# A change to a kernel

A Trainium2 kernel in raw Bass. Each change is traced through the code before it is run; then its result is given, and at the end why.

## The inputs

From the reference program:

~~~python
D_MODEL = 1024
BATCH = 1
SEQ = 1024
DEPTH = 1
DEC_BATCH = 8
DEC_SEQ = 4
PAST_LEN = 256
PAGE_SIZE = 128
H_M = 4
DH_M = 128
W_M = H_M * DH_M
CHUNK = 64
F_BIAS_LO = 3.0
F_BIAS_HI = 6.0
H_D = 4
DQK_D = 64
DV_D = 2 * DQK_D
W_D = H_D * DV_D
Q_BLOCK = 128
D_FF = 2816
CONV_W = 3
EPS = 1e-6
IN_SIZES = (W_M, W_M, W_M, W_M, 2 * H_M, H_D * 2 * DQK_D, H_D * 2 * DQK_D, W_D, D_MODEL, D_MODEL)
D_IN = 4 * W_M + 2 * H_M + 2 * H_D * 2 * DQK_D + W_D + 2 * D_MODEL
kernel_name = 'hybrid_mlstm_diffattn_convffn_step'
~~~

The reference program's inputs, by name, type and shape:

~~~text
x_prompt: float32 [1, 1024, 1024]
x_sample: float32 [8, 4, 1024]
c_prompt: float32 [1, 1024]
c_sample: float32 [8, 1024]
cache_k: float32 [1, 20, 128, 4, 128]
cache_v: float32 [1, 20, 128, 4, 128]
page_table: int32 [8, 2]
state_C: float32 [1, 8, 4, 128, 128]
state_n: float32 [1, 8, 4, 128]
state_m: float32 [1, 8, 4]
state_conv: float32 [1, 8, 2, 2816]
w_ada: float32 [1, 1024, 6144]
b_ada: float32 [1, 6144]
g_pre_mix: float32 [1, 1024]
g_post_mix: float32 [1, 1024]
w_in: float32 [1, 1024, 5640]
b_if: float32 [1, 8]
g_mlstm: float32 [1, 512]
lambda_q1: float32 [1, 64]
lambda_k1: float32 [1, 64]
lambda_q2: float32 [1, 64]
lambda_k2: float32 [1, 64]
g_diff: float32 [1, 512]
w_proj_m: float32 [1, 512, 1024]
w_proj_d: float32 [1, 512, 1024]
w_out: float32 [1, 1024, 1024]
g_pre_ffn: float32 [1, 1024]
g_post_ffn: float32 [1, 1024]
w_up: float32 [1, 1024, 5632]
conv_w: float32 [1, 3, 2816]
conv_b: float32 [1, 2816]
w_down: float32 [1, 2816, 1024]
~~~

## The kernel

This version passes the check below. Parts that the changes do not touch are left out, as marked.

~~~python
import math
from contextlib import ExitStack
import concourse.bass as bass
from concourse import mybir
from concourse.alu_op_type import AluOpType as ALU
ACT = mybir.ActivationFunctionType
F32 = mybir.dt.float32
F32R = mybir.dt.float32r
I32 = mybir.dt.int32
AX_X = mybir.AxisListType.X
P = 128
D_MODEL, SEQ, DEC_B, DEC_T, PAST, PAGE = 1024, 1024, 8, 4, 256, 128
# ... lines 13 to 28 left out
ADA_CHUNKS = 6 * D_MODEL // NC_
# ... lines 30 to 40 left out
def build(nc, ins, outs):
    I, O = ins, outs
# ... lines 43 to 67 left out
    ps = base.enter_context(nc.psum_tensor("ps", [P, 8, 512], F32))
# ... lines 69 to 92 left out
    tile_done = sem("tile_done")
# ... lines 94 to 119 left out
    def gemm_tile(pe, slot, kt, cols, j, a_hi, a_lo, bank, rows_ready=None, first=1):
# ... lines 121 to 134 left out
    def all_ended(engine, ended, own):
        for n, x in enumerate(ended):
            if n != own:
                engine.wait_ge(x, 1)
    first_ended = [sem(f"first_ended_{e}") for e in ("sp", "act", "dve", "pe", "pool")]
    decode_ended = [sem(f"decode_ended_{e}") for e in ("sp", "act", "dve", "pe", "pool")]
    recurrence_ended = [sem(f"recurrence_ended_{e}") for e in ("sp", "act", "dve", "pe", "pool")]
    mix_ended = [sem(f"mix_ended_{e}") for e in ("sp", "act", "dve", "pe", "pool")]
# ... lines 143 to 160 left out
    s_grow = early("s_grow")
# ... lines 162 to 204 left out
    with ExitStack() as scope:
# ... lines 206 to 269 left out
        FIRST = 8
        PAIRS, LATER = ADA_CHUNKS // 2, FIRST // 2
        def pair_in(s):
            return LATER + s if 0 <= s < PAIRS - LATER else None
        def gate_in(s):
            return s - 2 if 0 <= s - 2 < PAIRS - LATER else None
# ... lines 276 to 280 left out
        def first_pool(pool):
# ... lines 282 to 354 left out
            pool.drain().then_inc(first_ended[4], 1)
        def first_sp(sp):
# ... lines 357 to 382 left out
            def gate_store(g):
                sp.wait_ge(s_grow, g + 1)
# ... lines 385 to 393 left out
            sp.wait_ge(s_ada, PAIRS)
# ... lines 395 to 404 left out
            sp.wait_ge(s_ada, PAIRS)
# ... lines 406 to 414 left out
            sp.drain().then_inc(first_ended[0], 1)
        def first_act(act):
# ... lines 417 to 439 left out
            def gate_rows(g):
# ... lines 441 to 443 left out
                act.activation(gate_row[:, g % 4, :], ps[0:TOK_C, BT, BG_:BG_ + NC_], ACT.Copy).then_inc(s_grow, 1)
# ... lines 445 to 512 left out
            act.drain().then_inc(first_ended[1], 1)
        def first_dve(dve):
# ... lines 515 to 539 left out
            def condition_cols(p):
                g = p - LATER
# ... lines 542 to 698 left out
            dve.drain().then_inc(first_ended[2], 1)
        def first_pe(pe):
# ... lines 701 to 726 left out
            def condition_tr(p):
# ... lines 728 to 730 left out
                if p == LATER:
                    pe.wait_ge(s_vect, 6)
                if p > LATER:
                    pe.wait_ge(s_grow, p - LATER)
# ... lines 735 to 738 left out
            def gate_tr(g):
                pe.wait_ge(s_adat, 4 * (LATER + g + 1))
                if g:
                    pe.wait_ge(s_grow, g)
# ... lines 743 to 765 left out
                    if k == KT - 1:
                        mm.then_inc(tile_done, 1)
            x_tr(0)
            x_tr(1)
            pe.wait_ge(s_vl, 16 * len(VECS))
            pe.wait_ge(s_ct, 2)
            pe.transpose(ps[:, BA, NC_:NC_ + NVEC], vec_rows[:], ident[0:NVEC, 0:NVEC]).then_inc(s_vecp, 1)
            x_tr(2)
            x_tr(3)
            x_tr(4)
            x_tr(5)
            x_tr(6)
            pe.wait_ge(s_vect, 5)
            pe.wait_ge(s_sel, 3)
            condition(0)
            x_tr(7)
            condition_tr(0)
            x_tr(8)
            for half in range(2):
                pe.wait_ge(s_xe[half], NTT)
            pe.wait_ge(w_hi_first, 1)
            pe.wait_ge(s_ahi, 1)
            for j in range(2):
                first_products(0, 0, j)
            pe.wait_ge(w_lo_first, 1)
            for j in range(2):
                first_products(0, 2, j)
            condition(1)
            pe.wait_ge(s_alo, 1)
            for j in range(2):
                first_products(0, 1, j)
            condition_tr(1)
            first_tiles(1)
            condition(2)
            pe.wait_ge(w_lo_ready, 1)
            first_tiles(2)
            condition_tr(2)
            condition(3)
            first_tiles(3)
            condition_tr(3)
            for k in range(4, KT):
                first_tiles(k)
            pe.wait_ge(s_adat, 4 * LATER)
            pe.wait_ge(s_lam, 7)
            pe.wait_ge(s_czero, 2)
            pe.matmul(ps[:, BT, 500:501], ones[0:1, :], lam_e[:, 0:1], start=True, stop=True).then_inc(s_vecp, 1)
            pe.wait_ge(s_iflo, 2)
            pe.wait_ge(z_evac[0], 1)
            factors = [(k, a) for k in range(KT) for a in (acts_hi, acts_lo)]
            for m, (k, a) in enumerate(factors):
                for b in range(NTB):
                    mm = pe.matmul(ps[:, b, 0:TB], if_w[:, k, :], a[:, k, b * TB:(b + 1) * TB],
                                   start=(m == 0), stop=(m == len(factors) - 1))
            mm.then_inc(s_ifmm, 1)
            slot(0)
            def last_tile(c):
                w = [x[:, c % 2, :].rearrange("p (k n) -> p k n", k=KT) for x in (w_hi, w_lo)]
                order = products(KT)
                for b in range(NTB):
                    for n, (k, wi, ai) in enumerate(order):
                        mm = pe.matmul(ps[:, 3 + b, 0:TB], w[wi][:, k, P:2 * P], (acts_hi, acts_lo)[ai][:, k, b * TB:(b + 1) * TB],
                                       start=(n == 0), stop=(n == len(order) - 1))
                    mm.then_inc(z_block if b < NTB - 1 else tile_done, 1)
            for c in range(1, IN_CHUNKS):
                pe.wait_ge(w_lo_ready, c + 1)
                for j in range(2):
                    if c == 1 and j == 0:
                        pe.wait_ge(s_ifev, 4)
                    pe.wait_ge(z_evac[j], c)
                    if (c, j) == (IN_CHUNKS - 1, 1):
                        pe.wait_ge(s_ffl, 48)
                        pe.wait_ge(s_arow, PAIRS)
                        for k in range(FT // 2):
                            tr = pe.transpose(ps[:, BA, 40 * k:40 * (k + 1)], conv_rows[:, k * P:(k + 1) * P], ident[0:40, 0:40])
                        tr.then_inc(s_conv_tr, 1)
                        last_tile(c)
# ... lines 842 to 847 stand in the diff
    MZ_TILES = M_CHUNKS * PER_CHUNK
    GATE0 = MZ0 + M_CHUNKS
    UNITS = H * NCH
    HALVES = 2 * MZ_TILES // UNITS
    SPLIT_EVERY = UNITS // M_CHUNKS
    tr_full = sem("tr_full")
    tr_free = sem("tr_free")
    kv_stored = sem("kv_stored")
    a_scores = sem("a_scores")
    a_max_ = sem("a_max")
    a_exp = sem("a_exp")
    a_coef = sem("a_coef")
    a_diff = sem("a_diff")
    a_pv = sem("a_pv")
    a_out = sem("a_out")
    a_sq = sem("a_sq")
    a_ms = sem("a_ms")
    o_rstd = sem("o_rstd")
    o_norm = sem("o_norm")
    o_tr = sem("o_tr")
    o_cols = sem("o_cols")
    o_cols_2 = sem("o_cols_act")
    o_stored = sem("o_stored")
    n_rows = sem("n_rows")
    n_rows_t = sem("n_rows_t")
    mz_evac = sem("mz_evac")
    mz_stored = [sem("mz_stored0"), sem("mz_stored1")]
    SCALE_D = DQK ** -0.5
    SCALE_M = DH ** -0.5
    PV1 = DH + 1
    FILLS_KV = 4
    def fills_before(u):
        return sum((v % NCH + 4) // 4 for v in range(u)) + FILLS_KV * min(u // NCH + 1, H)
    with ExitStack() as scope:
        cur[0] = scope
        z_d1 = [sb(f"z_d{x}1", [P, SEQ]) for x in "qkv"]
        assert nc.sbuf_base == w_ada_at + 12 * SEQ
        sb("z_d0_home", [P, 3 * SEQ])
        zq, zk, zv = ([z_d0[n], z_d1[n]] for n in range(3))
        k_tok = sb("k_tok", [P, NCH, P])
        cols = sb("cols", [P, SEQ])
        v_tok = sb("v_tok", [P, NCH, P])
        E_ = sb("e_maps", [P, 2, 2, SEQ])
        p_t = sb("p_t", [P, NCH, P])
        a_stat = sb("stat", [P, 2, 8])
        mix = sb("mix", [P, 2, NCH, DH])
        ssq = sb("ssq", [P, 2, 2, NCH])
        sqj = sb("sqj", [P, P], mybir.dt.bfloat16)
        row_in = sb("row_in", [H * NCH, 5, P])
        out_z = sb("out_z", [P, 2, TB])
        BS, BO, BTR, BZ = 0, 4, 5, 7
        def z_row(t):
            n = t // NTB
            return Z_MQ + n if n < 3 * H else Z_MO + n - 3 * H
        def tiles_before(u):
            return HALVES * u // 2
        with nc.Block() as block:
            @block.sync
            def _(sp):
                first_sp(sp)
                all_ended(sp, first_ended, 0)
                def load_head(h):
                    for dst, z in ((zq, Z_DQ), (zk, Z_DK), (zv, Z_DV)):
                        sp.dma_start(dst[h % 2][:], ZT[z + h, :, 0:SEQ]).then_inc(d_loaded[h % 2], 16)
                def z_store(t):
                    sp.wait_ge(mz_evac, t + 1)
                    sp.dma_start(ZT[z_row(t), :, t % NTB * TB:(t % NTB + 1) * TB], out_z[:, t % 2, :])\
                        .then_inc(mz_stored[t % 2], 16)
                load_chunk(sp, 0, w_cols(I["w_in"][0], 2 * NC_), KT, MZ0 + 1)
                sp.wait_ge(s_rst, 96)
                sp.dma_start(row_in[:], ROWS.rearrange("q h (c t) -> (h c) q t", c=NCH)).then_inc(n_rows, 16)
                sp.dma_start(decay_p[:], ENDS[3].unsqueeze(0).broadcast_to((P, H * NCH))).then_inc(n_rows, 16)
                for u in range(UNITS):
                    h, i = u // NCH, u % NCH
                    if u == 1:
                        sp.wait_ge(z_late, 16)
# ... lines 924 to 949 left out
            def _(pool):
                first_pool(pool)
                all_ended(pool, first_ended, 4)
# ... lines 953 to 957 left out
            def _(act):
                first_act(act)
                all_ended(act, first_ended, 1)
# ... lines 961 to 1001 left out
                        z_out(t)
                    if u:
                        act.wait_ge(a_pv, u)
                    for n in range((i + 4) // 4):
                        cnt = min(4, i + 1 - 4 * n)
                        fill(f + n, p_t[:, 4 * n:4 * n + cnt, :], cnt)
                    if u % 2 == 0:
                        z_out(t)
                    if u:
                        square(u - 1)
                    if u % SPLIT_EVERY == 1:
                        n = MZ0 + u // SPLIT_EVERY + 1
                        split_hi(act, n % 2, loads_of(n), TILEM + PER_CHUNK * (u // SPLIT_EVERY))
                square(UNITS - 1)
                z_out(MZ_TILES - 1)
                act.wait_ge(n_rows_t, 1)
                act.activation(rows_t[:], ps[:, BZ, 0:5 * H * NCH].rearrange("p (q r) -> p q r", q=5), ACT.Copy).then_inc(n_rows_t, 1)
                act.wait_ge(o_tr, 2 * H)
                act.wait_ge(o_stored, 16 * (H - 1))
                act.activation(cols[:, 512:SEQ], ps[:, BTR + 1, :], ACT.Copy, scale=gain_t[:, 2 * H - 1:2 * H]).then_inc(o_cols_2, 1)
            @block.vector
            def _(dve):
                first_dve(dve)
                all_ended(dve, first_ended, 2)
                def out_rows(u):
                    dve.wait_ge(a_pv, u + 1)
                    dve.tensor_scalar(mix[:, u // NCH % 2, u % NCH, :], ps[:, BO, 0:DH], a_stat[:, u % 2, 2:3], None, ALU.mult).then_inc(a_out, 1)
                def norm(h):
                    dve.wait_ge(a_sq, NCH * (h + 1))
                    q = ssq[:, h % 2]
                    dve.tensor_scalar(q[:, 0, :], q[:, 0, :], 1.0 / DH, EPS, ALU.mult, ALU.add).then_inc(a_ms, 1)
                    dve.wait_ge(o_rstd, h + 1)
                    for part in ([slice(0, NCH)] if h < H - 1 else [slice(0, 4), slice(4, NCH)]):
                        dve.tensor_tensor(mix[:, h % 2, part], mix[:, h % 2, part], q[:, 1, part].unsqueeze(2).broadcast_to(
                            (P, part.stop - part.start, DH)), ALU.mult).then_inc(o_norm, 1)
                def out_cols(h):
                    for hf in range(2 if h < H - 1 else 1):
                        dve.wait_ge(o_tr, 2 * h + hf + 1)
                        if h:
                            dve.wait_ge(o_stored, 16 * h)
                        dve.tensor_scalar(cols[:, 512 * hf:512 * hf + 512], ps[:, BTR + hf, :], gain_t[:, H + h:H + h + 1], None, ALU.mult)\
                            .then_inc(o_cols, 1)
                for u in range(UNITS):
                    h, i = u // NCH, u % NCH
                    keys = (i + 1) * P
                    st_, E = a_stat[:, u % 2], E_[:, u % 2]
                    sc = ps[:, BS:BS + 4, :].rearrange("p (m b) n -> p m (b n)", m=2)
                    diag = sc[:, :, i * P:keys]
                    dve.wait_ge(a_scores, u + 1)
                    dve.tensor_tensor(diag, diag, mask_q[:].unsqueeze(1).broadcast_to((P, 2, P)), ALU.add).then_inc(a_max_, 1)
                    dve.wait_ge(a_max_, 3 * u + 1)
                    dve.tensor_reduce(st_[:, 4:6], sc[:, :, 0:keys], AX_X, ALU.max).then_inc(a_max_, 1)
                    dve.wait_ge(a_max_, 3 * u + 2)
                    dve.tensor_scalar(st_[:, 4:6], st_[:, 4:6], -SCALE_D, None, ALU.mult).then_inc(a_max_, 1)
                    if u:
                        out_rows(u - 1)
                    if h and i == 2:
                        out_cols(h - 1)
                    dve.wait_ge(a_exp, 2 * u + 2)
                    dve.reciprocal(st_[:, 2:4], st_[:, 0:2]).then_inc(a_coef, 1)
                    dve.wait_ge(a_coef, 2 * u + 1)
                    dve.scalar_tensor_tensor(out=st_[:, 6:7], in0=st_[:, 3:4], scalar=neg_lam[:],
                                             in1=st_[:, 0:1], op0=ALU.mult, op1=ALU.mult).then_inc(a_coef, 1)
                    dve.wait_ge(a_coef, 2 * u + 2)
                    dve.scalar_tensor_tensor(out=E[:, 0, 0:keys], in0=E[:, 1, 0:keys], scalar=st_[:, 6:7],
                                             in1=E[:, 0, 0:keys], op0=ALU.mult, op1=ALU.add).then_inc(a_diff, 1)
                    if u % SPLIT_EVERY == 2:
                        n = MZ0 + u // SPLIT_EVERY + 1
                        split_lo(dve, n % 2, n + 1)
                    if h and i == 1:
                        norm(h - 1)
                out_rows(UNITS - 1)
                norm(H - 1)
                dve.wait_ge(n_rows_t, 2)
                dve.tensor_scalar(rows_t[:, Q_WEND, :], rows_t[:, Q_WEND, :], SCALE_M, None, ALU.mult).then_inc(n_rows_t, 1)
                out_cols(H - 1)
# ... lines 1078 to 1084 stand in the diff
                    for n, b in enumerate(blocks):
                        tr = pe.transpose(ps[:, BTR + f % 2, n * P:(n + 1) * P], b, ident[:])
                    tr.then_inc(tr_full, 1)
                def out_tr(h, f):
                    pe.wait_ge(o_norm, h + 1)
                    pe.wait_ge(tr_free, f)
                    for hf in range(2):
                        if h == H - 1:
                            pe.wait_ge(o_norm, h + hf + 1)
                        for c in range(4):
                            tr = pe.transpose(ps[:, BTR + hf, c * P:(c + 1) * P], mix[:, h % 2, 4 * hf + c, :], ident[:])
                        tr.then_inc(o_tr, 1)
                def scores(u):
                    h, i = u // NCH, u % NCH
                    if i == 0:
                        pe.wait_ge(d_loaded[h % 2], 48 * (h // 2 + 1))
                    if u:
                        pe.wait_ge(a_exp, 2 * u)
                    keys = (i + 1) * P
                    for k0 in range(0, keys, 512):
                        k1 = min(keys, k0 + 512)
                        for m in range(2):
                            mm = pe.matmul(ps[:, BS + 2 * m + k0 // 512, 0:k1 - k0],
                                           zq[h % 2][m * DQK:(m + 1) * DQK, i * P:(i + 1) * P],
                                           zk[h % 2][m * DQK:(m + 1) * DQK, k0:k1], start=True, stop=True)
                    mm.then_inc(a_scores, 1)
                def z_half(n):
                    t, hf = n // 2, n % 2
                    c, j, b = t // PER_CHUNK, t // NTB % 2, t % NTB
                    if n % (2 * PER_CHUNK) == 0:
                        pe.wait_ge(w_lo_ready, MZ0 + c + 1)
                    if hf == 0 and t:
                        pe.wait_ge(mz_evac, t)
                    w = [x[:, c % 2, :].rearrange("p (k n) -> p k n", k=KT) for x in (w_hi, w_lo)]
                    order = products(KT)
                    for m in range(len(order) // 2 * hf, len(order) // 2 * (hf + 1)):
                        k, wi, ai = order[m]
                        mm = pe.matmul(ps[:, BZ, 0:TB], w[wi][:, k, j * P:(j + 1) * P],
                                       (acts_hi, acts_lo)[ai][:, k, b * TB:(b + 1) * TB],
                                       start=(m == 0), stop=(m == len(order) - 1))
                    if hf:
                        mm.then_inc(tile_done, 1)
                z_half(0)
                z_half(1)
                scores(0)
                for u in range(UNITS):
                    h, i = u // NCH, u % NCH
                    f = fills_before(u)
                    if i == 0:
                        for n in range(FILLS_KV):
                            src = (zv, zk)[n // 2][h % 2]
                            fill(f - FILLS_KV + n, [src[:, (4 * (n % 2) + c) * P:(4 * (n % 2) + c + 1) * P] for c in range(4)])
                    if h and i == 2:
                        out_tr(h - 1, f)
                    if u + 1 < UNITS:
                        scores(u + 1)
                    if u:
                        z_half(HALVES * u)
                    pe.wait_ge(a_diff, u + 1)
                    if h and i == 2:
                        pe.wait_ge(o_cols, 2 * h)
                    for n in range((i + 4) // 4):
                        fill(f + n, [E_[:, u % 2, 0, c * P:(c + 1) * P] for c in range(4 * n, min(4 * n + 4, i + 1))])
                    if u:
                        z_half(HALVES * u + 1)
                    pe.wait_ge(tr_free, f + (i + 4) // 4)
                    if u:
                        pe.wait_ge(a_out, u)
                    for c in range(i + 1):
                        mm = pe.matmul(ps[:, BO, 0:DH], p_t[:, c, :], v_tok[:, c, :], start=(c == 0), stop=(c == i))
                    mm.then_inc(a_pv, 1)
                    z_half(HALVES * u + 2)
                pe.wait_ge(n_rows, 32)
                pe.wait_ge(mz_evac, MZ_TILES)
                for q in range(5):
                    tr = pe.transpose(ps[:, BZ, q * 32:(q + 1) * 32], row_in[:, q, :], ident[0:32, 0:32])
                tr.then_inc(n_rows_t, 1)
                out_tr(H - 1, fills_before(UNITS))
    B8 = range(DEC_B)
    HALF_B = DEC_B // 2
    PE_STEPS = (["tok", "s_m", "num1"] + [("kt", 0)] + [x for b in B8[1:] for x in (("sc", b - 1), ("kt", b))] + [("sc", DEC_B - 1)]
                + ["pt", "pv", "o_cols", ("ct", 0)] + [x for b in B8[1:] for x in (("ct", b), ("cq", b - 1))] + [("cq", DEC_B - 1)]
                + ["n_new", ("cu", 0), "h_cols", ("cu", 1)])
    ACT_STEPS = (["tok_k", "tok_v", "tok_mk", "tok_mv", "tok_q", "o_gate", "d"] + [("kt", b) for b in B8]
                 + ["exp0", "exp1", "ptn", "sq"] + [("ct", b) for b in B8] + ["sq_h"])
    DVE_STEPS = (["one", "q_pad", "mq_pad", "negg", "wm", "w", "num1", "nq", "nqs", "nqi"]
                 + ["max", "nmax", "rsum", "coef", "diff", "at", "o_r", "o_ms", "o_nrm", "kw"] + [("hd", h) for h in range(H)]
                 + ["num", "den", "abs", "max_h", "rec", "h"] + [("ca", b, h) for b in range(HALF_B) for h in range(H)]
                 + ["ms", "hn"] + [("nn", h) for h in range(H)] + [("hm", h) for h in range(H)]
                 + [("ca", b, h) for b in range(HALF_B, DEC_B) for h in range(H)])
    POOL_STEPS = ["at0", "q0", "mq0", "pow_o", "pow_h"]
    d_small, d_norm = sem("d_small"), sem("d_norm")
    d_zs = sem("d_zs")
    d_tables = sem("d_tables")
    d_kl = [sem("d_kl0"), sem("d_kl1")]
    d_vl = sem("d_vl")
    d_c = sem("d_c")
    d_st, d_late = sem("d_stored"), sem("d_stored_late")
    pes, acs, dvs, pos = (Steps("d_pe", PE_STEPS), Steps("d_act", ACT_STEPS), Steps("d_dve", DVE_STEPS),
                          Steps("d_pool", POOL_STEPS))
    TILEG = TILEM + MZ_TILES
    GATE_TILES = GATE_CHUNKS * PER_CHUNK
    DEC_TILES = GATE_TILES // 2
    AT_TOK = 3
    AT_K = [4 + b for b in range(DEC_B)] + [12]
    AT_PT, AT_PV, AT_O = 13, 14, 15
    AT_C = [16 + b // 2 for b in range(DEC_B)]
    AT_CU, AT_H, AT_CU2 = 20, 22, 23
    PROJ0, TILE4 = GATE0 + GATE_CHUNKS, TILEG + GATE_TILES
    BG = 6
    gate_evac = sem("gate_evac")
    GB = 3
    gate_stored = [sem(f"gate_stored{i}") for i in range(GB)]
    NEWC = NPG * PAGE
    NK = NEWC + TS
    def counted(part, first=0):
        at_ = [first]
        def until(n):
            for t in range(at_[0], n):
                part(t)
            at_[0] = max(at_[0], n)
        return until
    def behind(t):
# ... lines 1208 to 1244 left out
    with ExitStack() as scope:
# ... lines 1246 to 1294 left out
        def decode_sp(sp):
# ... lines 1296 to 1336 left out
            sp.drain().then_inc(decode_ended[0], 1)
        def decode_pool(pool):
# ... lines 1339 to 1345 left out
            pool.drain().then_inc(decode_ended[4], 1)
        def decode_act(act):
# ... lines 1348 to 1404 left out
            act.drain().then_inc(decode_ended[1], 1)
        def decode_dve(dve):
# ... lines 1407 to 1505 left out
            dve.drain().then_inc(decode_ended[2], 1)
        def decode_pe(pe):
# ... lines 1508 to 1624 left out
            pe.drain().then_inc(decode_ended[3], 1)
# ... lines 1626 to 1660 left out
    with ExitStack() as scope:
# ... lines 1662 to 1689 left out
        def recurrence_sp(sp):
            all_ended(sp, decode_ended, 0)
# ... lines 1692 to 1716 left out
        def recurrence_pool(pool):
            all_ended(pool, decode_ended, 4)
# ... lines 1719 to 1740 left out
        def recurrence_act(act):
            all_ended(act, decode_ended, 1)
# ... lines 1743 to 1801 left out
        def recurrence_dve(dve):
            all_ended(dve, decode_ended, 2)
            ndv.done(dve.memset(v_1[:, :, :, DH:PV1], 1.0), "ones")
            def k_weighted(c):
                npe.wait(dve, ("kT", c))
                if c >= 2:
                    npe.wait(dve, ("cu", c - 2))
                ndv.done(dve.tensor_tensor(k_w[:, c % 2], bank4(BK), over(col(Q_WEND, c), P), ALU.mult), ("kw", c))
            def weights(c):
                npe.wait(dve, ("s", c))
                nac.wait(dve, ("d", c))
                if c >= 2:
                    npe.wait(dve, ("num", c - 2))
                ndv.done(dve.scalar_tensor_tensor(out=flat(w_t[:, c % 2]), in0=ps[:, BSC, :], scalar=SCALE_M,
                                                  in1=flat(g_ch[:, c % LS]), op0=ALU.mult, op1=ALU.mult), ("w", c))
            def out_gains(h):
                nac.wait(dve, ("mo", h))
                ndv.done(dve.tensor_scalar(mo_g[:, h], mo_g[:, h], gain_t[:, h:h + 1], None, ALU.mult), ("mog", h))
            def out_cols(c):
                npe.wait(dve, ("o_tr", c))
                ndv.wait(dve, ("mog", H - 1))
                own = mo_g[:, :, c * P:(c + 1) * P]
                ndv.done(dve.tensor_tensor(own, bank4(BOUT), own, ALU.mult), ("cols", c))
            def gates(t):
                if behind(t) is not None:
                    split_lo(dve, behind(t) % 2, behind(t) + 1)
            until = counted(gates, DEC_TILES + 1)
            until(M_TILE0)
            k_weighted(0)
            weights(0)
            until(M_TILE0 + 1)
            for c in CH:
                s = c % 2
                if c + 1 < NCH:
                    k_weighted(c + 1)
                npe.wait(dve, ("cu", c))
                if c:
                    npo.wait(dve, ("cd", c))
                    ndv.done(dve.tensor_tensor(by_pair(c_st[:, 1 - s]), by_pair(c_dec[:]), pair_banks(BC, PV1), ALU.add), ("st", c))
                else:
                    ndv.done(dve.tensor_copy(by_pair(c_st[:, 1 - s]), pair_banks(BC, PV1)), ("st", c))
                q = den[:, s]
                dn = ps[:, BN:BN + 2, 0:2 * PV1].rearrange("p g (h v) -> p g h v", h=2)[:, :, :, DH]
                if c >= 2:
                    ndv.wait(dve, ("hn", c - 2))
                    npe.wait(dve, ("o_tr", c - 2))
                ndv.done(dve.tensor_scalar(q[:, 0, :].rearrange("p (g h) -> p g h", g=2), dn, -1.0, None, ALU.mult), ("neg", c))
                ndv.wait(dve, ("neg", c))
                ndv.done(dve.tensor_tensor(q[:, 0, :].rearrange("p (g h) -> p g h", g=2), dn,
                                           q[:, 0, :].rearrange("p (g h) -> p g h", g=2), ALU.max), ("abs", c))
                ndv.wait(dve, ("abs", c))
                ndv.done(dve.tensor_tensor(q[:, 0, :], q[:, 0, :], col(Q_EMT, c), ALU.max), ("floor", c))
                ndv.wait(dve, ("floor", c))
                ndv.done(dve.reciprocal(q[:, 1, :], q[:, 0, :]), ("rec", c))
                ndv.wait(dve, ("rec", c))
                ndv.done(dve.tensor_tensor(by_pair(mix_t[:, s]), pair_banks(BN, DH),
                                           by_pair(over(q[:, 1, :], DH)), ALU.mult), ("h", c))
                if c + 1 < NCH:
                    weights(c + 1)
                if c:
                    out_cols(c - 1)
                else:
                    out_gains(0)
                    out_gains(1)
                nac.wait(dve, ("sq", c))
                ndv.done(dve.reduce_sum(q[:, 2, :], sq_junk[:], AX_X), ("ssum", c))
                ndv.wait(dve, ("ssum", c))
                ndv.done(dve.tensor_scalar(q[:, 2, :], q[:, 2, :], 1.0 / DH, EPS, ALU.mult, ALU.add), ("ms", c))
                npo.wait(dve, ("pow", c))
                ndv.done(dve.tensor_tensor(mix_t[:, s], mix_t[:, s], over(q[:, 3, :], DH), ALU.mult), ("hn", c))
                if c == 0:
                    out_gains(2)
                    out_gains(3)
                until(AT_NEXT[c] + 1)
            out_cols(NCH - 1)
            until(GATE_TILES + 1)
            for k in range(EARLY_HEADS):
                dve.wait_ge(early_hi, k + 1)
                dve.tensor_tensor(acts_lo[:, k, 0:OWN], branch[:, k, 0:OWN], acts_hi[:, k, 0:OWN].bitcast(F32), ALU.subtract)\
# ... lines 1881 to 1887 stand in the diff
                if c:
                    ndv.wait(pe, ("kw", c - 1))
                for h in range(H):
                    tr = pe.transpose(ps[:, BK, h * P:(h + 1) * P], mk[:, s, h], ident[:])
                npe.done(tr, ("kT", c))
                if c:
                    nac.wait(pe, ("v", c - 1))
                if c >= 3:
                    ndv.wait(pe, ("cols", c - 3))
                for h in range(H):
                    tr = pe.transpose(ps[:, BV, h * P:(h + 1) * P], mv[:, s, h], ident[:])
                npe.done(tr, ("vT", c))
                if c:
                    ndv.wait(pe, ("w", c - 1))
                for h in range(H):
                    mm = pe.matmul(ps[:, BSC, h * P:(h + 1) * P], mk[:, s, h], mq[:, s, h], start=True, stop=True)
                npe.done(mm, ("s", c))
            def out_tr(c):
                ndv.wait(pe, ("hn", c))
                nac.wait(pe, ("v", min(c + 2, NCH - 1)))
                if c:
                    ndv.wait(pe, ("cols", c - 1))
                for h in range(H):
                    tr = pe.transpose(ps[:, BOUT, h * P:(h + 1) * P], mix_t[:, c % 2, h], ident[:])
                npe.done(tr, ("o_tr", c))
            def pair(b, h):
                return ps[:, b + h // 2, h % 2 * PV1:h % 2 * PV1 + PV1]
            def gates(t):
                pe.wait_ge(gate_evac, t)
                gate_tile(pe, t, BGATE)
            until = counted(gates, DEC_TILES)
            until(M_TILE0 - 1)
            prepare(0)
            until(M_TILE0)
            for c in CH:
                s = c % 2
                if c + 1 < NCH:
                    prepare(c + 1)
                until(AT_NUM[c])
                nac.wait(pe, ("v", c))
                ndv.wait(pe, ("w", c))
                if c:
                    ndv.wait(pe, ("h", c - 1))
                    npo.wait(pe, ("qi", c))
                for h in range(H):
                    mm = pe.matmul(pair(BN, h), w_t[:, s, h], v_1[:, s, h], start=True, stop=(c == 0))
                    if c:
                        mm = pe.matmul(pair(BN, h), i_ch[:, c % LS, h], c_st[:, s, h], start=False, stop=True)
                npe.done(mm, ("num", c))
                ndv.wait(pe, ("kw", c))
                if c:
                    ndv.wait(pe, ("st", c - 1))
                for h in range(H):
                    mm = pe.matmul(pair(BC, h), k_w[:, s, h], v_1[:, s, h], start=True, stop=True)
                npe.done(mm, ("cu", c))
                until(AT_TR[c])
                if c:
                    out_tr(c - 1)
                if c == NCH - 1:
                    ndv.wait(pe, ("st", c))
                    for h in range(H):
                        tr = pe.transpose(ps[:, BK, h * P:(h + 1) * P], c_st[:, NCH % 2, h, 0:DH], ident[:])
                    npe.done(tr, "c_tr")
                until(AT_NEXT[c])
            out_tr(NCH - 1)
            until(GATE_TILES)
            pe.drain().then_inc(recurrence_ended[3], 1)
    gate_loaded = [sem("gate_m_loaded"), sem("gate_d_loaded")]
    gated = [sem("gated_m"), sem("gated_d")]
    samples_hi, samples_lo = sem("samples_hi"), sem("samples_lo")
    merged_sum = sem("merged_sum")
    merged_hi = sem("merged_hi")
    merged_lo = sem("merged_lo")
    OUT0, TILE5 = PROJ0 + 4, TILE4 + 2 * KT
    OUT_CHUNKS = D_MODEL // NC_
    HALF_OF = {(0, 0): 1, (1, 0): 2, (0, 1): 3, (1, 1): 4}
# ... lines 1964 to 2001 left out
    with ExitStack() as scope:
# ... lines 2003 to 2017 left out
        def mix_sp(sp):
            all_ended(sp, recurrence_ended, 0)
# ... lines 2020 to 2060 left out
            sp.drain().then_inc(mix_ended[0], 1)
        def mix_pool(pool):
            all_ended(pool, recurrence_ended, 4)
# ... lines 2064 to 2079 left out
            pool.drain().then_inc(mix_ended[4], 1)
        def mix_act(act):
            all_ended(act, recurrence_ended, 1)
# ... lines 2083 to 2126 left out
            act.drain().then_inc(mix_ended[1], 1)
        def mix_dve(dve):
            all_ended(dve, recurrence_ended, 2)
# ... lines 2130 to 2203 left out
            dve.drain().then_inc(mix_ended[2], 1)
        def mix_pe(pe):
# ... lines 2206 to 2291 left out
            pe.drain().then_inc(mix_ended[3], 1)
# ... lines 2293 to 2311 left out
    with ExitStack() as outer:
# ... lines 2313 to 2321 left out
        with ExitStack() as scope:
# ... lines 2323 to 2352 left out
            with nc.Block() as block:
                @block.sync
                def _(sp):
# ... lines 2356 to 2358 left out
                    all_ended(sp, mix_ended, 0)
# ... lines 2360 to 2388 left out
                def _(pool):
# ... lines 2390 to 2392 left out
                    all_ended(pool, mix_ended, 4)
# ... lines 2394 to 2423 left out
                def _(act):
# ... lines 2425 to 2427 left out
                    all_ended(act, mix_ended, 1)
# ... lines 2429 to 2479 left out
                def _(dve):
# ... lines 2481 to 2483 left out
                    all_ended(dve, mix_ended, 2)
# ... lines 2485 to 2498 left out
                            dve.wait_ge(f_conv, 3 * n + w)
                            ins_ = dve.scalar_tensor_tensor(out=out, in0=src, scalar=conv_weight(f, w), in1=out,
                                                            op0=ALU.mult, op1=ALU.add)
                        ins_.then_inc(f_conv, 1)
                    def mul_b(i, j, tile):
                        dve.wait_ge(tile_done, tile)
                        dve.wait_ge(f_gelu, 2 * i + j + 1)
                        for dst, src in parts(conv[j], 3 * j):
                            dve.tensor_tensor(dst, dst, src, ALU.mult).then_inc(f_mul, 1)
                    def g_low(i, j):
                        n = 2 * i + j
                        dve.wait_ge(g_hi_s, 2 * n + 1)
                        dve.tensor_tensor(g_lo[:, j, 0:SEQ], conv[j][:, TAIL:TAIL + SEQ], g_hi[:, j, 0:SEQ].bitcast(F32),
                                          ALU.subtract).then_inc(g_lo_s, 1)
                        dve.wait_ge(g_hi_s, 2 * n + 2)
                        dve.tensor_tensor(g_lo[:, j, SEQ:T].rearrange("p (b t) -> p b t", b=DEC_B), seqs(conv[j])[:, :, TAIL:],
                                          g_hi[:, j, SEQ:T].rearrange("p (b t) -> p b t", b=DEC_B).bitcast(F32),
                                          ALU.subtract).then_inc(g_lo_s, 1)
                    def add_down(k, tile, adds):
                        dve.wait_ge(tile_done, tile)
                        dve.wait_ge(f_add, adds)
                        dve.tensor_tensor(by_bank(f_t[:, k, :]), by_bank(f_t[:, k, :]), banks(3 * (k % 2)), ALU.add)\
                            .then_inc(f_add, 1)
                    for w in range(CONV_W):
                        conv_op(0, 0, w, True)
                    for w in range(CONV_W):
                        conv_op(0, 1, w, True)
                    split_lo(dve, 0, FFN0 + 3)
                    for j in range(2):
                        mul_b(0, j, TILE6 + 3 + j)
                    for j in range(2):
                        g_low(0, j)
                    dve.wait_ge(f_add, KT)
                    def pair(i, q, n):
                        t0 = tiles_at(i)
                        split_lo(dve, (q + 1) % 2, n)
                        for w in range(CONV_W):
                            conv_op(i, 0, w)
                        for k in range(KT):
                            add_down(k, t0 + 3 + k, KT * (i - 1) + k + 1)
                            if k < CONV_W:
                                conv_op(i, 1, k)
                            if k == CONV_W:
                                split_lo(dve, q % 2, n + 1)
                        split_lo(dve, (q + 1) % 2, n + 2)
                        for j in range(2):
                            mul_b(i, j, t0 + 11 + j)
                            g_low(i, j)
                    with dve.Fori(0, 2 * (NPAIR // 2) - 1, 2) as m:
                        for q in range(2):
                            pair(m + 1 + q, q, FFN0 + 3 * m + 3 * q + 4)
                    dve.wait_ge(fg_loaded, 32)
                    def y_stat(t):
                        dve.wait_ge(fy_ss, t + 1)
                        dve.tensor_scalar(f_stat(t, 1), f_stat(t, 0), 1.0 / D_MODEL, EPS, ALU.mult, ALU.add).then_inc(fy_v, 1)
                    def y_gain(t):
                        r = token_rows(t)
                        dve.wait_ge(fy_ss, t + 1)
                        if t >= FY:
                            dve.wait_ge(fy_stored[t % FY], 16 * (t // FY))
                        dve.tensor_tensor(fy[r, t % FY, :].rearrange("p (b n) -> p b n", b=2), f_banks(t),
                                          f_gain[r, t // NCH, :].rearrange("p (b n) -> p b n", b=2), ALU.mult).then_inc(fy_g, 1)
                    def y_out(t):
                        r = token_rows(t)
                        y = fy[r, t % FY, :]
                        dve.wait_ge(fy_rstd, t + 1)
                        for g, (a, b) in enumerate(FX):
                            if t == a:
                                dve.wait_ge(fx_loaded[g], 16)
                        dve.wait_ge(fy_g, t + 1)
                        dve.scalar_tensor_tensor(out=y, in0=y, scalar=f_stat(t, 2), in1=fx[r, t, :], op0=ALU.mult, op1=ALU.add).then_inc(fy_x, 1)
                    for t in range(NTT):
                        y_stat(t)
                        y_gain(t)
                        y_out(t)
                @block.tensor
                def _(pe):
# ... lines 2576 to 2582 stand in the diff
                            if k < 2:
                                pe.wait_ge(left, counts[k])
                            else:
                                pe.wait_ge(f_add, KT * (i + 1) + k - 1)
                            gemm_tile(pe, slot, 2, D_MODEL, k, g_hi, g_lo, 3 * (k % 2))
                    def pair(i, q, n):
                        pe.wait_ge(w_lo_ready, n + 1)
                        for j in range(2):
                            pe.wait_ge(f_mul, 6 * i - 3 + 3 * j)
                            gemm_tile(pe, q % 2, KT, NC_, j, mg_hi, mg_lo, 3 * j)
                        pe.wait_ge(w_lo_ready, n + 2)
                        down(i - 1, (q + 1) % 2, a_evac, (6 * i + 3, 6 * i + 6))
                        pe.wait_ge(w_lo_ready, n + 3)
                        for j in range(2):
                            pe.wait_ge(f_add, KT * (i + 1) - 1 + j)
                            gemm_tile(pe, q % 2, KT, NC_, j, mg_hi, mg_lo, 3 * j)
                    pe.wait_ge(w_lo_ready, FFN0 + 2)
                    for j in range(2):
                        pe.wait_ge(a_evac, 3 * j + 3)
                        gemm_tile(pe, 1, KT, NC_, j, mg_hi, mg_lo, 3 * j)
                    for m in range(0, 2 * (NPAIR // 2) - 1, 2):
                        for q in range(2):
                            pair(m + 1 + q, q, FFN0 + 3 * m + 3 * q + 2)
                    pe.wait_ge(a_kept, 2 * FT)
                    for c in range(LV_F):
                        for q in range(3):
                            f = LV_F * q + c
                            if f < FT:
                                mm = pe.matmul(ps[lv_group(q)[0], 6 + c // 4, c % 4 * P:c % 4 * P + P], last_vals[:, f, :], ident[:],
                                               start=True, stop=True, skip_group_check=True)
                    mm.then_inc(lv_tp, 1)
                    def rows_so_far(t):
                        c0 = first_token(t)
                        for k in range(KT):
                            pe.matmul(ps[:, 2 * (t % 4) + k // 4, k % 4 * P:k % 4 * P + P], f_t[:, k, c0:c0 + P], ident[:],
                                      start=(k % 4 == 0), stop=False, skip_group_check=True)
                    def last_down(t):
                        c0 = first_token(t)
                        w = [x[:, 0, :].rearrange("p (k n) -> p k n", k=2) for x in (w_hi, w_lo)]
                        for k in range(2):
                            for n, (wi, ai) in enumerate(((0, 0), (1, 0), (0, 1))):
                                for hf in range(2):
                                    mm = pe.matmul(ps[:, 2 * (t % 4) + hf, :], (g_hi, g_lo)[ai][:, k, c0:c0 + P],
                                                   w[wi][:, k, hf * 512:hf * 512 + 512],
                                                   start=False, stop=(k == 1 and n == 2), skip_group_check=True)
                        mm.then_inc(tile_done, 1)
                    pe.wait_ge(f_add, KT * NPAIR)
                    pe.wait_ge(f_mul, 6 * NPAIR - 3)
                    rows_so_far(0)
                    pe.wait_ge(f_mul, 6 * NPAIR)
                    rows_so_far(1)
                    rows_so_far(2)
                    pe.wait_ge(w_lo_ready, FFN0 + 3 * NPAIR)
                    pe.wait_ge(g_lo_s, 4 * NPAIR)
                    for t in range(NTT):
                        last_down(t)
                        u = t + 3
                        if u < NTT:
                            if u == 3:
                                pe.wait_ge(lv_rows, 3)
                            else:
                                pe.wait_ge(fy_g, u - 3)
                            rows_so_far(u)
    base.close()
_OUTS = [
    ("y_prompt", (1, SEQ, D_MODEL)), ("y_sample", (DEC_B, DEC_T, D_MODEL)),
    ("k_prompt", (1, 1, SEQ, H, 2 * DQK)), ("v_prompt", (1, 1, SEQ, H, DH)),
    ("C_prompt", (1, 1, H, DH, DH)), ("n_prompt", (1, 1, H, DH)), ("m_prompt", (1, 1, H)),
    ("conv_prompt", (1, 1, CONV_W - 1, D_FF)),
    ("k_sample", (1, DEC_B, DEC_T, H, 2 * DQK)), ("v_sample", (1, DEC_B, DEC_T, H, DH)),
    ("C_sample", (1, DEC_B, H, DH, DH)), ("n_sample", (1, DEC_B, H, DH)), ("m_sample", (1, DEC_B, H)),
    ("conv_sample", (1, DEC_B, CONV_W - 1, D_FF)),
]
def kernel(**inputs):
    import numpy as _np
    import concourse.bacc as _bacc
# ... lines 2659 to 2671 left out
~~~

## The check

Each version is built for the chip and then run in the instruction-level simulator with its race detector on. The run must end, and the outputs must be finite and agree with the reference within bounds. A version can fail by a data race, a semaphore race, a deadlock, NaN or inf, wrong values, a read of memory that it has not written, or a refusal by the build. The simulator fills memory that was never written with NaN and refuses most reads of bytes that still belong to an earlier tile.

## Change 1, to the kernel above

~~~diff
--- before.py
+++ after.py
@@ -842,6 +842,7 @@
                     else:
                         gemm_tile(pe, c % 2, KT, NC_, j, acts_hi, acts_lo, 3 * j)
                     slot(2 * c - 1 + j)
+            pe.wait_ge(s_grow, PAIRS - LATER)
             pe.drain().then_inc(first_ended[3], 1)
     PER_CHUNK = 2 * NTB
     MZ0, TILEM = IN_CHUNKS, 2 * IN_CHUNKS
@@ -1078,7 +1079,6 @@
             @block.tensor
             def _(pe):
                 first_pe(pe)
-                all_ended(pe, first_ended, 3)
                 def fill(f, blocks):
                     if f >= 2:
                         pe.wait_ge(tr_free, f - 1)
@@ -1881,7 +1881,7 @@
                     .then_inc(early_lo, 1)
             dve.drain().then_inc(recurrence_ended[2], 1)
         def recurrence_pe(pe):
-            all_ended(pe, decode_ended, 3)
+            pe.wait_ge(decode_ended[2], 1)
             def prepare(c):
                 s = c % LS
                 pe.wait_ge(n_l[s], 80 * (c // LS + 1))
@@ -2576,7 +2576,6 @@
                     decode_pe(pe)
                     recurrence_pe(pe)
                     mix_pe(pe)
-                    all_ended(pe, mix_ended, 3)
                     def down(i, slot, left, counts):
                         pe.wait_ge(g_lo_s, 4 * i + 4)
                         for k in range(KT):
~~~

### Trace

1. Hunks in order.
 - Hunk 1, end of `first_pe`: adds `pe.wait_ge(s_grow, PAIRS - LATER)` ahead of the drain that raises `first_ended[3]`. It touches only `s_grow`.
 - Hunk 2, second block: removes PE's waits on `first_ended` 0, 1, 2, 4. The code behind it uses banks BS 0-3, BO 4, BTR 5-6, BZ 7, plus `w_hi`, `w_lo` and `acts`.
 - Hunk 3, `recurrence_pe`: four waits on `decode_ended` become one, index 2 (DVE). The code behind it uses BGATE, BK, BV, BSC, BN, BC, BOUT.
 - Hunk 4, last block: removes PE's waits on `mix_ended` 0, 1, 2, 4. The code behind it first uses banks 0-5, `mg_hi`, `mg_lo` and the weight slots.

2. Can the new wait hang? `gate_rows` raises `s_grow` by one per gate, and `gate_in` admits g = 0 to PAIRS-LATER-1, so the total is PAIRS-LATER. PE has issued every `gate_tr` by then. It has already passed `pe.wait_ge(s_arow, PAIRS)`, and this wait asks ACT for nothing that follows PE's drain. The count is reachable. `s_grow` has one printed incrementer.

3. Hunk 2, `scores(0)` writes banks 0 upward. Could first-phase readers still be in banks 0-5? It waits `d_loaded[0]` at 48. Those DMAs are issued by `load_head` on SP, defined after `all_ended(sp, first_ended, 0)`. SP has therefore seen ACT, DVE, Pool and PE finish before issuing them, and each DMA completion carries that order to PE. From `scores(0)` on, PE has everything the removed waits gave.

4. Fills of `zv` and `zk` into banks 5 and 6 come after `scores(0)` in PE's queue. Fills 0 and 1 have no `tr_free` wait, yet PE has already waited on `d_loaded`. The conv transposes in BA, whichever bank that is, are covered for these fills. PV in bank 4 comes later still.

5. That leaves `z_half(0)` and `z_half(1)`, which write bank 7 ahead of `scores(0)`. Their wait is `w_lo_ready` at MZ0+1, the chunk before the `MZ0 + 1` load issued by SP in the second block, so it may be satisfied inside `first_dve`. Who still reads bank 7? BA and BT are not printed; GEMM tiles take 3*j to 3*j+2, banks 0-5, which leaves 6 and 7 for these two. If BT is 7, ACT's last read is `ps[0:TOK_C, BT, BG_:BG_ + NC_]`, exactly what the added wait closes: all PAIRS-LATER reads have completed.

6. DVE's reads of BT, the condition columns and probably column 500, come from work whose results PE consumed earlier (`s_adat` and the tiles made from them). DVE's `split_lo` for chunk MZ0 stands late in its queue, though the lines are left out. The same-engine completion order into that increment cannot be checked here. If BA were 7, the reader of `conv_rows` transposes would need similar cover; those lines are also left out.

7. Operands of `z_half(0)`: `w_hi` and `w_lo` slot 0 are guarded by `w_lo_ready`, and `acts_hi`/`acts_lo` were already read by PE for every earlier chunk. Nothing new is read. Later halves wait `mz_evac`, and that evacuation is on ACT behind its own `all_ended`.

8. Hunk 3. PE first runs `until(M_TILE0 - 1)`, with `pe.wait_ge(gate_evac, t)` per tile, then `prepare(0)`, which waits `n_l[s]` at 80. Which decode reads of PSUM could remain? DVE's list ends with `ms`, `hn`, `nn`, `hm` and the second half of `ca`. `hn` needs Pool's `pow_h`, and the `ms` input comes from ACT's last step `sq_h`. So DVE's drain plausibly follows ACT's and Pool's last decode steps. ACT's gate evacuations are counted by `gate_evac`. SP reads no PSUM, and its loads in `recurrence_sp` follow `all_ended(sp, decode_ended, 0)`. The exact waits in `decode_dve` are left out.

9. Output buffers of recurrence are written by PE only into PSUM, since TensorE writes nothing else, as the Trainium skill's PSUM page states. An outstanding decode store by SP therefore cannot collide with PE.

10. Hunk 4. The first GEMMs wait `w_lo_ready` FFN0+2 and `a_evac` 3, then 6, covering three banks per j. Their banks 0-5 are released by that evacuation, three banks per j. `down` additionally waits `g_lo_s` and `a_evac` counts; banks 6-7 come after `a_kept`. `mg_hi` and `mg_lo` were needed by the FFN tiles that produced `a_evac`. No uncovered access shows.

11. No wait cycle appears, because three hunks only drop waits and the added one is met. The riskiest access is `z_half(0)` into bank 7, closed for ACT by the new `s_grow` wait and for DVE by `w_lo_ready` at MZ0+1. The next riskiest is the gate bank after decode. The forecast is a pass; a PSUM race through an unprinted reader is the remaining doubt.

Verdict before the run: it passes the check (chance of passing: 77 in 100).

### Result

The version failed with a data race.

~~~text
PsumBankConflict: PSUM bank conflict (core 0): PE WRITE(ps) and the earlier DVE READ(ps) both use PSUM bank 5, partitions 0-31, and nothing orders them: the earlier instruction is DVE instruction #164 and engine PE is only synchronized with DVE instructions through #160.
Prior Instruction I-1514 : DVE TensorCopy wait:S[tile_done]>=12 out=[dt.float32@stage_last_54_set+704:[[1056, 128], [1, 352]]] in=[dt.float32@ps_set+2560:[[4096, 128], [1, 352]]]  update:S[z_last_evac]++1
Current Instruction I-3460 :  PE Matmult out=[dt.float32@ps_set+2560:[[4096, 128], [1, 128]]] in=[dt.float32@ident_set:[[128, 128], [1, 128]], dt.float32@z_dv0_57_set:[[1024, 128], [1, 128]]] start_tensor_calc=True stop_tensor_calc=True is_transpose=True tile_size=(128, 128) tile_position=(0, 0) 
~~~

## Trying a fix

PE's write is a transpose of `z_dv0` at `ps_set+2560`, and 2560 = 5*512: `fill` with f = 0 into bank `BTR`. The earlier access is DVE #164, a copy of bank 5 behind `tile_done` at 12 that raises `z_last_evac`. This is the evacuation of the last `last_tile` block, `3 + b` with b = 2. PE knows DVE only through #160, so `d_loaded[0]` does not carry DVE's end; head 0's first load was likely issued inside `first_sp`, against steps 3 and 4. Hunk 2 removed the wait that ordered this read. A repair must order both PSUM readers' first phase before banks 0-6 are reused. DVE's end covers #164; ACT's end covers likely unprinted reads of banks 0-6. Placed after `z_half(1)`, bank 7 work stays early.

~~~diff
--- before.py
+++ after.py
@@ -1127,4 +1127,6 @@
                 z_half(0)
                 z_half(1)
+                pe.wait_ge(first_ended[1], 1)
+                pe.wait_ge(first_ended[2], 1)
                 scores(0)
                 for u in range(UNITS):
~~~

DVE raises `first_ended[2]` from its drain, after #164, so the bank 5 transposes follow that read; `first_ended[1]` does the same for ACT. The passing kernel waited for both counts earlier, and neither engine's first phase needs `z_half`, so no new wait cycle shows. For the reuse of the banks SP and Pool need no wait, because neither touches PSUM. The remaining doubt is a second fault further on, in the shortened decode wait or the dropped `mix_ended` waits, whose readers are partly left out. Chance of passing: 76 in 100.

The patched version passed the check.

The run passed, and the patched version was not run on a chip. The DVE wait cures the fault; the ACT wait adds order whose need no run showed. "A repair must order both PSUM readers' first phase" says too much: the message names only DVE, and ACT's reads, beyond the printed one of `BT` that the added `s_grow` wait covers, were a guess at left-out lines. The halves in bank 7 stay early; the later overlap with ACT's and DVE's first phases goes. Hunks 3 and 4 ran in the patched version and nothing was raised there, but the left-out lines that would show what orders their readers are not printed.

## Why change 1 failed

The Trainium skill's PSUM page gives the rule: a TensorE write and a VectorE read of one bank and quadrant must be ordered. Before the change, `all_ended(pe, first_ended, 3)` supplied that order through DVE's drain. On a chip an overlap raises `PSUM_COLLISION`, and an early transpose would also overwrite the last tile's block in bank 5 before it is staged. How often this would occur was not measured.

The trace in hindsight. Step 3 went wrong. It took `load_head` being "defined after `all_ended(sp, first_ended, 0)`" as proof that head 0's loads were issued there. A definition is not a call, and no printed line of the second block calls it for head 0. The printed code pointed the other way: `zq, zk, zv = ([z_d0[n], z_d1[n]] for n in range(3))` takes head 0's buffers from `z_d0`, while the second scope's printed lines create only `z_d1`. An early load of head 0 is therefore likely.

Step 4 inherited the error for fills 0 and 1, although it had noticed their missing `tr_free` wait. No step set the banks of `last_tile`, 3 to 5, beside `BTR` = 5.

Step 11 said bank 7 was closed for DVE by `w_lo_ready`, after step 6 had said that order could not be checked. It also ranked bank 7 as the riskiest access, while the fault was in bank 5. The patched version keeps those halves before its new waits, and the simulator raised nothing there.

To carry over. When a phase-end wait on another engine is removed, take the old phase's last PSUM accesses bank by bank and find the wait that orders the next access of each bank by another engine behind them. A DMA semaphore carries that order only if the call that issues the DMA, not the helper's definition, stands behind a wait or an explicit drain that itself follows those accesses.
